# A change to a kernel

A Trainium2 kernel in raw Bass. Each change is traced through the code before it is run; then its result is given, and at the end why.

## The inputs

From the reference program:

~~~python
D_MODEL = 1024
BATCH = 1
SEQ = 512
DEPTH = 1
CHUNK = 64
N_META = 16
N_PAD = CHUNK - N_META
EPS = 1e-6
SSD_EXPAND = 2
SSD_D_INNER = SSD_EXPAND * D_MODEL
SSD_HEAD_DIM = 64
SSD_N_HEADS = SSD_D_INNER // SSD_HEAD_DIM
SSD_N_GROUPS = 8
SSD_HEADS_PER_GROUP = SSD_N_HEADS // SSD_N_GROUPS
SSD_D_STATE = 128
SSD_CONV_W = 4
SSD_CONV_DIM = SSD_D_INNER + 2 * SSD_N_GROUPS * SSD_D_STATE
SC_WIDTH = D_MODEL
SC_CONV_W = 3
N_BRANCH = 2
PEER_HEADS = 8
PEER_N_KEYS = 128
PEER_N_EXPERTS = PEER_N_KEYS * PEER_N_KEYS
PEER_D_KEY = 256
PEER_HALF = PEER_D_KEY // 2
PEER_TOPK = 16
PEER_BLOCK = CHUNK
PROJ_SIZES = (
    SSD_D_INNER,
    SSD_D_INNER,
    SSD_N_GROUPS * SSD_D_STATE,
    SSD_N_GROUPS * SSD_D_STATE,
    SSD_N_HEADS,
    SC_WIDTH,
    SC_WIDTH,
    SC_WIDTH,
    N_BRANCH * D_MODEL,
)
PROJ_TOTAL = sum(PROJ_SIZES)
MIX_WIDTH = D_MODEL
ATTN_WIDTH = MIX_WIDTH // 2
N_HEADS = 8
HEAD_DIM = ATTN_WIDTH // N_HEADS
POOL_WIDTH = MIX_WIDTH - ATTN_WIDTH
def setup_inputs(seed=0):
    out = dict(first_inputs(seed))
    for name, value in second_inputs(seed + 1).items():
        if name != "x":
            out[name + "_2"] = value
    return out
def setup_inputs(seed=0):
    import zlib
    import numpy as np
    out = dict(_drawn_inputs(seed))
    spreads = {}
    factors = {'ssd_conv_b': 3.663, 'ssd_d': 12.163, 'ssd_norm': 3.027, 'ln_ffn': 3.686}
    for name, (base, spread) in spreads.items():
        noise = np.random.default_rng([zlib.crc32(name.encode()), seed]).standard_normal(out[name].shape)
        drawn = base * np.exp(spread * noise) if base else spread * noise
        out[name] = __import__('jax').numpy.asarray(drawn.astype(out[name].dtype))
    for name, factor in factors.items():
        out[name] = (out[name] * factor).astype(out[name].dtype)
    return out
~~~

## The kernel

This version passes the check below. Parts that the changes do not touch are left out, as marked.

~~~python
import itertools
from contextlib import ExitStack
import numpy as np
import concourse.bass as bass
from concourse import mybir
F32 = mybir.dt.float32
U32 = mybir.dt.uint32
ALU = mybir.AluOpType
ACT = mybir.ActivationFunctionType
AX = mybir.AxisListType
MUL, ADD, SUB = ALU.mult, ALU.add, ALU.subtract
T = 512
NT = 4
META = 16
WSLOT = 2304
G = 8
# ... lines 17 to 30 left out
SCANS = ((0, 1), (1, 4))
GROUPS = ((0, 1), (1, 2), (2, 4))
SECOND = (("attend", 0, 2), ("attend", 2, 3), ("feed", 0, 3), ("attend", 3, 4), ("feed", 3, 4), ("out", 3, 4))
VPE = (1, 2)
VW = 1.5
SX = 1.8
# ... lines 37 to 55 left out
class Count:
    def __init__(self, sem):
        self.sem, self.n, self.names, self.counted = sem, 0, {}, False
    def up(self, *name):
        self.n += 1
        if name:
            self.names[name] = self.n
        return self.sem, 1
    def mark(self, *name):
        self.names[name] = self.n
    def at(self, *name):
        return self.sem, self.names[name] if self.counted else 1
    def last(self):
        return self.sem, self.n
    def value(self, n):
        return self.sem, n
class Waits:
    def __init__(self, e):
        self.e, self.had = e, {}
    def wait_ge(self, sem, n):
        if n > self.had.get(sem.name, 0):
            self.had[sem.name] = n
            self.e.wait_ge(sem, n)
# ... lines 79 to 82 left out
class Plan:
    def __init__(self):
        self.units, self.bank, self.slot, self.loads = [], {}, {}, []
# ... lines 86 to 89 left out
        self.use = [None] * 8
        self.p = self.v = 0.0
        self.stage = None
    def add(self, *u, p=0.0, v=0.0):
        self.units.append(u)
        self.p += p
        self.v += v
    def take(self, key, which, emptied):
        i = self.rings[which][self.turn[which] % len(self.rings[which])]
        self.turn[which] += 1
        self.hold(key, i, emptied)
    def hold(self, key, i, emptied):
        self.bank[key] = (i, self.use[i])
        self.use[i] = emptied
    def load(self, key, src, n, emptied, place=None):
# ... lines 105 to 109 left out
        old = held[k - n_] if k >= n_ else ("dve", "h2e", NT - 1) if place == "last" else None
# ... lines 111 to 114 left out
def group(t0, t1):
    nt = t1 - t0
    m0 = META if t0 == 0 else 0
    chunks = ([(0, 16, None)] if m0 else []) + [(m0 + 128 * c, 128, c) for c in range(nt)]
    return nt, m0, m0 + 128 * nt, 128 * nt, chunks
def first_column(q, back):
    return max(0, group(*SCANS[q])[1] - back)
def scan_of(s):
    return 1 if s else 0
def columns_of(s):
    t0, t1 = GROUPS[s]
    first = t0 - SCANS[scan_of(s)][0]
    return t1 - t0, 128 * (t1 - t0), 128 * first, first
def before_chunk(q, g, c):
    n = len(group(*SCANS[q])[4])
    if c >= 2:
        return g, c - 2
    return (g - 1, c + 2 * ((n - 1 - c) // 2)) if g else None
# ... lines 133 to 136 left out
def merge(pl, *streams):
    live = [[0.0, s, *x] for *x, s in ((y[1], y[2] if len(y) > 2 else 1.0, y[0]) for y in streams) if s is not None]
    while live:
        one = min(live, key=lambda x: x[0])
        p, v = pl.p, pl.v
        if next(one[1], None) is None:
            live.remove(one)
            continue
        one[0] += max(pl.p - p, pl.v - v) * one[3] + one[2]
        yield True
def until(word, step):
    for x in step:
# ... lines 149 to 151 left out
def plan_turn(pl, tag, cols):
# ... lines 153 to 155 left out
    for s in range(len(cols)):
        for half in range(2):
            pl.take(("turn", tag, s, half), ("two", "five")[half] if tag == ("ch", 1) else "lo",
# ... lines 159 to 161 left out
def plan_scan(pl, A, q, t0, t1):
    nt, m0, n, nr, chunks = group(t0, t1)
    nc_ = len(chunks)
    pl.add("phase", ("mixer", q))
    pl.stage = ("mixer", q, 0)
    yield from plan_turn(pl, ("mix", q), list(range(nt)) + ([1] if m0 else []))
# ... lines 168 to 170 left out
    else:
        pl.take(("dt", q), "lo", ("dve", "dt", q))
    pl.add("dt", q, p=nc_ * mmc(64))
    yield True
    def steps():
        pl.add("steps", q, v=2.0)
    def decay():
        if q:
            pl.hold(("cum", q), 7, ("act", "decay", q))
# ... lines 180 to 188 stand in the diff
                pl.load(("wsc", q, j, 0), A["wsc"][j, :, 0:2048], 2048, ("pe", "sprod", q, j, 1))
            elif s_ == 0:
                pl.load(("wsc", q, j, 1), A["wsc"][j, :, 2048:3072], 1024, ("pe", "sprod", q, j, 0))
            pl.take(("sprod", q, j, s_), "lo", {2: ("act", "keepx", q, j), 1: ("dve", "times", q, j),
                                                0: ("dve", "short", q, j)}[s_])
# ... lines 194 to 197 left out
    def group_units(g):
        def product(s_):
            if s_ % 2 == 0:
                pl.load(("wg", q, g, s_ // 2), A["wg"][g, s_ // 2], 2048, ("pe", "prod", q, g, s_ + 1))
            pl.take(("prod", q, g, s_), "lo", ("act", "xin", q, g, s_))
            pl.add("prod", q, g, s_, p=mmc(n))
        def zproduct(half):
            if half == 0:
                pl.load(("wg", q, g, 2), A["wg"][g, 2], 2048, ("pe", "zprod", q, g, (nt - 1) // 2))
            pl.take(("zprod", q, g, half), "lo", ("act", "z", q, g, half))
# ... lines 208 to 214 left out
    def pipeline(units, begin):
        for k in range(len(units) + 2):
            for lag in range(3):
                if 0 <= k - lag < len(units) and units[k - lag][lag] is not None:
                    units[k - lag][lag]()
            if k in begin:
# ... lines 221 to 242 stand in the diff
        def across(c):
            col, w_, k = chunks[c]
            pl.take(("outer", q, g, c), "hi", ("dve", "state", q, g, c))
            pl.add("outer", q, g, c, p=256 / 600.0)
            if k is not None:
                yield True
                pl.take(("y", q, g, c), "hi", ("dve", "yin", q, g, c))
                pl.add("y", q, g, c, p=(256 + 256 + 256) / 600.0)
                yield True
            pl.add("state", q, g, c, v=vc(256) * (3 if k is not None else 1))
# ... lines 253 to 261 stand in the diff
            if c:
                yield from across(c - 1)
    for step in range(G + 1):
        if step == 1:
            yield "clear"
        if q:
            pl.stage = ("mixer", q, step)
        lead = (group_units(step) if step < G else []) + (short_units(step - 1) if step else [])
        if step == G:
# ... lines 271 to 277 stand in the diff
    if q < 2:
        pl.stage = ("late", q)
        pl.add("ynorm", q, 1, v=nt * vc(256))
    def gate_products(j):
        pl.load(("wgate", q, j), A["wgate"][j], 2048, ("pe", "oprod", q, j, 1))
        pl.take(("oprod", q, j, 0), "hi", ("act", "gates", q, j))
# ... lines 284 to 289 left out
    for j in range(AHEAD_GATES[q] - 1):
        yield from gate_products(j)
    if q == 2:
        yield "gated"
    for i in range(4 * nt):
        pl.take(("yturn", q, i), "lo", ("act", "yturn", q, i))
        pl.add("yturn", q, i, p=0.48)
        yield True
    yield from gate_products(AHEAD_GATES[q] - 1)
    pl.stage = ("sum", q)
    for j in range(8):
        if j >= AHEAD_GATES[q]:
            yield from gate_products(j)
        pl.take(("oprod", q, j, 2), "lo", ("dve", "mg", q, j))
# ... lines 304 to 312 left out
    for hf in range(2):
        for part in range(2):
            pl.load(("wo", q, hf, part), A["wo"][hf, part], 2048, ("pe", "wo", q, hf, part, nt - 1))
            for t in range(nt):
                if part == 0:
                    pl.take(("wo", q, hf, t), "lo", ("dve", "wo", q, hf, t))
                pl.add("wo", q, hf, part, t, p=mmc(512, 4), v=part * vc(512))
                yield True
def plan_choose(pl, A, q, t0, t1, done):
    nt = t1 - t0
# ... lines 323 to 325 left out
        pl.stage = ("query", q)
    if q == 0:
        pl.rings.update(lo=(0, 1, 2), hi=(3, 4, 5))
    yield from plan_turn(pl, ("ch", q), range(nt))
# ... lines 330 to 374 left out
def plan_attend(pl, A, t0, t1):
    nt = t1 - t0
    nr = 128 * nt
    pl.add("phase", ("attend", t0))
    pl.stage = ("attend", t0)
# ... lines 380 to 398 left out
    def decay(hs):
# ... lines 400 to 402 left out
    def value(part, t):
# ... lines 404 to 458 left out
    pl.stage = ("heads", t0)
# ... lines 460 to 486 left out
    pl.stage = ("wout", t0)
# ... lines 488 to 494 left out
def plan_feed(pl, A, t0, t1, outs=()):
    nt = t1 - t0
    nr = 128 * nt
    pl.add("phase", ("feed", t0))
    pl.stage = ("feed", t0)
# ... lines 500 to 526 left out
        pl.stage = ("feed", t0, j // 6)
# ... lines 528 to 550 left out
        pl.stage = ("down", t0, hf)
# ... lines 552 to 607 left out
        yield 2 if t in VPE else 4
def make_plan(A):
# ... lines 610 to 614 left out
    def main(pl):
        scan = [plan_scan(pl, A, q, t0, t1) for q, (t0, t1) in enumerate(SCANS)]
# ... lines 617 to 623 left out
        pl.rings.update(lo=(0, 1), hi=(3, 4))
        yield from until("normed", choose[1])
        pl.stage = ("query", 1)
        yield from until("gated", sums[2])
        yield from until("scored0", choose[1])
        pl.stage = ("top", 1)
        yield from until("chosen", choose[1])
        pl.stage = ("late", 2)
        yield from merge(pl, (choose[1], 0.001), (sums[2], CY))
        pl.rings.update(lo=(0, 1, 2), hi=(3, 4, 5))
        yield from choose[2]
        for what, t0, t1 in SECOND:
# ... lines 636 to 643 left out
            elif what == "feed":
                yield from plan_feed(pl, A, t0, t1, [(a, b) for w_, a, b in SECOND if w_ == "feed" and b <= t0])
            else:
                yield from plan_out(pl, A, t0, t1)
# ... lines 648 to 657 left out
    pl = Plan()
    rows = plan_experts(pl)
    given, waits_for = 0, next(rows)
    def more():
        nonlocal given, waits_for
        if waits_for is not None and waits_for not in done:
# ... lines 664 to 670 left out
        elif x is not None:
            given += x
        return x is not None
    due, spent = 0.0, {}
    for r, stage, cost in costs(pl):
# ... lines 676 to 682 left out
        due += sum(n * max(0.0, min(spent[stage], i + 1) - max(begun, i)) for i, n in enumerate(parts))
# ... lines 684 to 687 left out
def build(nc, A, out):
    with ExitStack() as ctx:
        sem = lambda n: ctx.enter_context(nc.semaphore(n))
        sbx = lambda cx, n, s, d=F32: cx.enter_context(nc.sbuf_tensor(n, s, d))
        sb = lambda n, s, d=F32: sbx(ctx, n, s, d)
        pe, act, dve = Count(sem("pe_done")), Count(sem("act_done")), Count(sem("dve_done"))
        counts = {"pe": pe, "act": act, "dve": dve}
        landed = [sem(f"weights_landed{i}") for i in range(NW + 7)]
        gathered = [sem(f"rows_landed{i}") for i in range(NR)]
        stored = [sem(f"stored{t}") for t in range(NT)]
# ... lines 698 to 703 stand in the diff
        W = {k: vec[:, a:b] for k, (a, b) in VEC.items()}
        ident, ut, sl, neg, ones = C["ident"], C["ut"], C["sl"], C["neg"], C["ones"]
        h2 = sb("h2", [128, NT, 1024])
        wdt = sb("wdt", [128, 256])
# ... lines 708 to 727 left out
        st = sb("st", [128, G, 256])
# ... lines 729 to 731 left out
        bank = [ctx.enter_context(nc.psum_tensor(f"ps{i}", [128, 512], F32)) for i in range(6)]
# ... lines 733 to 735 left out
        M, S, CH, AT, FD = {}, {}, {}, {}, {}
# ... lines 737 to 750 left out
        def scan_parts(q):
            nt, m0, n, nr, chunks = group(*SCANS[q])
            nc_ = len(chunks)
# ... lines 754 to 756 left out
            for i in range(2):
                parts += [(f"xdt{i}", [128, 256]), (f"xw{i}", [128, 256]), (f"btm{i}", [128, 128])]
                parts += [(f"sla{i}", [128, 4, 128]), (f"cbm{i}", [128, 128]), (f"mt{i}", [128, 4, 128])]
            parts += [(k, [128, nc_, 32]) for k in ("dt", "av", "ea", "et")]
            turns_ = [(f"dD{i}", [128, 2, 128]) for i in range(2)]
            return wide_, parts, turns_, [("ac", [128, nc_, 32])], [("te", [128, nc_, 32])]
# ... lines 763 to 777 left out
        with ExitStack() as pm:
# ... lines 779 to 786 left out
            wide_, parts, turns_, ac, te = scan_parts(0)
            o = lay(m, arena, 0, [("yh", [128, 8, 256]), ("uT", [128, 8, 144]), ("scT", [128, 8, 128])])
            o = lay(m, arena, o, wide_ + parts + turns_ + ac + te)
            lay(m, arena, o - 512, [(f"sp{i}", [128, 64]) for i in range(3)])
            o = lay(S[0], arena, o, sum_parts(0) + [("mg", [128, 8, 128])])
            m = M[1] = {}
            wide_, parts, turns_, ac, te = scan_parts(1)
            after = lay(m, arena, 0, [("yh", [128, 8, 768]), ("scT", [128, 8, 384]), ("uT", [128, 8, 384])])
            aside = ("dt", "av", "ea", "et", "cbm1")
# ... lines 796 to 798 left out
            lay(m, wT, 0, ac)
# ... lines 800 to 823 left out
        with ExitStack() as pk:
# ... lines 825 to 831 left out
            for what, t0, t1 in SECOND:
                nt = t1 - t0
                nr = 128 * nt
                with ExitStack() as pa:
# ... lines 836 to 846 left out
                        if ("at", t0) in PLAIN:
                            m["rb"] = sbx(pa, f"rba_{t0}", [128, 128])
                    else:
                        m = FD[t0] = {}
                        m["hT"] = sbx(pa, f"hT2_{t0}", [128, 8, nr]) if t0 else fh
# ... lines 852 to 857 stand in the diff
                t0, t1 = SCANS[q]
                nt, m0, n, nr, chunks = group(t0, t1)
                rows = [(h2[:, t0 + t, :], 128, m0 + 128 * t, x_in[t0 + t]) for t in range(nt)]
                if m0:
                    rows.append((xm, 16, 0, meta_in))
                return rows, M[q]["uT"], W["lnmix"], sm[:, 40 + t0:40 + t0 + nt] if q else sm[:, 8:8 + len(rows)]
# ... lines 864 to 886 left out
        def y_norms(q, part):
            nt, nr, off, first = columns_of(q)
            g = slice(0, 7) if part == 0 else slice(7, 8)
            return [x[:, :, g] for x in [M[scan_of(q)]["ss"][:, first:first + nt, :]] + [S[q][f"rs{i}"] for i in range(3)]]
        def past(t):
            return lf[:, 0, :] if t == 1 else lfs[:]
        def diag_of(tag):
            if tag == ("ch", 1):
                return CH[1]["diag"]
            return M[1]["tmpx0"] if tag == ("mix", 1) else diag
        def up_of(t0, j):
            return AT[t0][f"up{j % 2}" if f"up{j % 2}" in AT[t0] else "up0"]
        def yh_of(q, c, g):
            return M[q]["yh"][:, g, 256 * c:256 * c + 256]
        pl = make_plan(A)
# ... lines 902 to 908 left out
        job_of = {u: i for i, u in enumerate(jobs)}
        consumers = ("dot", "vrow", "rows")
        narrow = NR0 + sum(2 if u[0] == "rows" else 1 for u in pl.units[:pl.units.index(("chosen", 1, 1, PIECES[1] - 1))]
                           if u[0] in consumers)
        slots, user, slot_of, before_of, value_of = [7, 5, 6, 0, 1, 2, 3, 4], {}, [], [], []
        for i in range(len(jobs)):
# ... lines 915 to 920 left out
            value_of.append(16 if user.get(s) is None else value_of[user[s]] + 16)
            user[s] = i
        def sync(e):
# ... lines 924 to 931 left out
            for u in pl.units:
                if u[0] == "load":
# ... lines 934 to 939 left out
                    slot, value = pl.slot[key]
# ... lines 941 to 947 left out
        def gpsimd(e):
            w = Waits(e)
            def gather(i):
# ... lines 951 to 959 left out
                if before_of[i] is not None:
                    old = jobs[before_of[i]]
                    w.wait_ge(*(pe.at("rows", *old[1:3], old[3] // 2) if old[0] == "row" else dve.at(*old)))
# ... lines 963 to 969 left out
            w.wait_ge(*pe.at("turn", ("mix", 0), SCANS[0][1]))
# ... lines 971 to 986 left out
        def tensor(e):
            w = Waits(e)
            def mm(o, l, r, start, stop):
                return e.matmul(o, l, r, start=start, stop=stop, skip_group_check=True)
            def ps(*key):
                i, before = pl.bank[key]
                if before is not None:
                    w.wait_ge(*counts[before[0]].at(*before[1:]))
                return bank[i]
            def weights(*key):
                slot, value = pl.slot[key]
                w.wait_ge(landed[slot], value)
                return wr[slot]
            for u in pl.units:
# ... lines 1001 to 1003 left out
                elif kind == "turn":
# ... lines 1005 to 1007 left out
                    if tag == ("mix", 0) and s == 0:
                        b = ps("turn", tag, s, 0)
# ... lines 1010 to 1012 left out
                    if tag in IDLE:
                        b = ps("turn", tag, s, 0)
                        for _ in range(IDLE[tag]):
                            mm(b[:, 0:128], ident, ident, True, True)
                    if tag in PLAIN:
                        for half in range(2):
                            b = ps("turn", tag, s, half)
# ... lines 1020 to 1032 left out
                    for half in range(2):
                        b = ps("turn", tag, s, half)
# ... lines 1035 to 1041 left out
                elif kind == "spread":
                    tag = u[1]
                    b = ps(*u)
# ... lines 1045 to 1047 left out
                elif kind == "dt":
                    q = u[1]
                    m = M[q]
                    nt, m0, n, nr, chunks = group(*SCANS[q])
                    b = ps("dt", q)
                    w.wait_ge(wdt_in, 16)
                    w.wait_ge(*act.at("turned", ("mix", q)))
                    for c, (col, w_, _) in enumerate(chunks):
# ... lines 1056 to 1059 left out
                elif kind == "decay":
                    q = u[1]
                    m = M[q]
                    nt, m0, n, nr, chunks = group(*SCANS[q])
                    b = ps("cum", q)
# ... lines 1065 to 1070 stand in the diff
                elif kind == "prod":
                    _, q, g, s_ = u
                    m = M[q]
                    n = group(*SCANS[q])[2]
                    wt = weights("wg", q, g, s_ // 2)
                    so = 1024 * (s_ % 2)
                    b = ps(*u)
# ... lines 1078 to 1082 left out
                elif kind == "zprod":
                    _, q, g, half = u
                    m = M[q]
                    nt, m0, n, nr, chunks = group(*SCANS[q])
                    wt = weights("wg", q, g, 2)
                    b = ps(*u)
# ... lines 1089 to 1094 left out
                elif kind == "sprod":
                    _, q, j, s_ = u
                    m = M[q]
                    nt, m0, n, nr, chunks = group(*SCANS[q])
# ... lines 1099 to 1101 left out
                    b = ps(*u)
# ... lines 1103 to 1106 left out
                elif kind == "back":
                    _, q, g, c = u
                    col, w_, _ = group(*SCANS[q])[4][c]
                    xg = M[q][f"xc{g % 2}"]
                    b = ps(*u)
                    w.wait_ge(*act.at("xc", q, g, 3))
# ... lines 1113 to 1123 stand in the diff
                    xg = M[q][f"xc{g % 2}"]
                    b = ps(*u)
                    mm(b[:, 0:128], xg[:, 2, col:col + 128], xg[:, 3, col:col + 128], True, True
                       ).then_inc(*pe.up(*u))
                elif kind == "outer":
                    _, q, g, c = u
                    m = M[q]
                    col, w_, _ = group(*SCANS[q])[4][c]
                    b = ps(*u)
# ... lines 1133 to 1135 left out
                elif kind == "y":
                    _, q, g, c = u
                    m = M[q]
                    col, w_, k = group(*SCANS[q])[4][c]
                    xg, dg = m[f"xc{g % 2}"], m[f"dD{g % 2}"]
                    b = ps(*u)
# ... lines 1142 to 1144 left out
                    w.wait_ge(*dve.at("mt", q, g, c))
                    w.wait_ge(*act.at("xdt", q, g, c))
                    for h in range(4):
                        mm(b[:, 64 * h:64 * h + 64], m[f"mt{c % 2}"][:, h, :], m[f"xdt{c % 2}"][:, 64 * h:64 * h + 64],
                           False, False)
                    if c or q:
                        w.wait_ge(*(dve.at("state", q, g, c - 1) if c else
                                    dve.at("state", q - 1, g, len(group(*SCANS[q - 1])[4]) - 1)))
                    mm(b[:, 256:512], xg[:, 3, col:col + 128], st[:, g, :], False, True).then_inc(*pe.up(*u))
                    pe.mark("scanned", q, g)
                elif kind == "yturn":
# ... lines 1156 to 1158 left out
                    b = ps(*u)
# ... lines 1160 to 1166 left out
                elif kind == "oprod":
                    _, q, j, k = u
                    nt, nr, off, first = columns_of(q)
                    m = M[scan_of(q)]
                    wt = weights("wgate", q, j) if k < 2 else weights("wso", q, j, k)
                    base = 1024 if k == 1 else 0
                    if k < 2:
                        src, off = m["uT"], off + group(*SCANS[scan_of(q)])[1]
                    else:
                        src, off = (S[q]["ynT"], 0) if k == 2 else (m["scT"], off)
                    b = bank[pl.bank["oprod", q, j, k - 1][0]] if k % 2 else ps(*u)
# ... lines 1178 to 1405 left out
        def scalar(e):
# ... lines 1407 to 1415 left out
            def softplus(e_, w_, l, *tag):
                w.wait_ge(*dve.at("negabs", *tag))
                e.activation(e_, l, ACT.Exp).then_inc(*act.up("sp_exp", *tag))
# ... lines 1419 to 1429 left out
            for u in pl.units:
# ... lines 1431 to 1434 left out
                elif kind == "norm":
# ... lines 1436 to 1440 left out
                    if normed is not None:
                        w.wait_ge(*dve.at("rsqrt", normed))
                    normed = tag
                    for s, (src, w_, col, landed_) in enumerate(rows):
                        if landed_ is not None:
# ... lines 1446 to 1453 left out
                elif kind == "turn":
# ... lines 1455 to 1460 left out
                    for half in range(2):
                        b = bank[pl.bank["turn", tag, s, half][0]]
                        w.wait_ge(*pe.at("turn", tag, s, half))
                        for k in range(4):
                            kk = 4 * half + k
                            e.activation(dst[:, kk, col:col + w_], b[:, 128 * k:128 * k + w_], ACT.Copy,
                                         scale=gv[:, kk:kk + 1]).then_inc(*act.up("turn", tag, s, half))
# ... lines 1468 to 1478 left out
                elif kind == "steps":
                    q = u[1]
                    m = M[q]
                    if q == 0:
                        e.activation(aneg[:], W["alog"], ACT.Exp).then_inc(*act.up("aexp"))
                    softplus(*[m[f"sp{i}"][:] for i in range(3)], "dt", q)
                elif kind == "decay":
                    q = u[1]
# ... lines 1487 to 1493 stand in the diff
                        e.activation(m["et"][:, c, :], b[:, 256 + 32 * c:288 + 32 * c], ACT.Exp
                                     ).then_inc(*act.up("decay", q))
                elif kind == "conv":
                    _, q, g, s_ = u
                    m = M[q]
                    n = group(*SCANS[q])[2]
                    x, tx = m[f"xp{xp_of[u]}"], m[f"tmpx{s_ % 2}"]
                    b = bank[pl.bank["prod", q, g, s_][0]]
                    if xp_from[u] is not None:
                        w.wait_ge(*dve.at(*xp_from[u]))
                    if q == 0:
                        e.activation(x[:, 0:3], C["zero"], ACT.Copy).then_inc(*act.up())
                    else:
                        w.wait_ge(*act.at("hist", q - 1, g, s_))
                        e.activation(x[:, 0:3], hist[:, 4 * g + s_, :], ACT.Copy).then_inc(*act.up())
                    w.wait_ge(*pe.at("prod", q, g, s_))
                    c0, c1 = (first_column(q, 3), first_column(q, 0)) if s_ == 3 else (0, 0)
                    e.activation(x[:, 3 + c0:3 + n], b[:, c0:n], ACT.Copy).then_inc(*act.up("xin", q, g, s_))
                    w.wait_ge(*act.last())
                    e.activation(hist[:, 4 * g + s_, :], x[:, n:n + 3], ACT.Copy).then_inc(*act.up("hist", q, g, s_))
# ... lines 1514 to 1516 left out
                    e.activation(tx[:, c1:n], x[:, c1:n], ACT.Copy, scale=W["convw"][:, q4:q4 + 1]
                                 ).then_inc(*act.up("tap", q, g, s_))
                elif kind == "smooth":
                    _, q, g, s_ = u
                    xg = M[q][f"xc{g % 2}"][:, s_, first_column(q, 0) if s_ == 3 else 0:]
                    w.wait_ge(*dve.at("conv", q, g, s_))
                    e.activation(xg, xg, ACT.Silu,
                                 bias=W["convb"][:, 4 * g + s_:4 * g + s_ + 1]).then_inc(*act.up("xc", q, g, s_))
                elif kind == "zkeep":
                    _, q, g, half = u
                    m = M[q]
                    nt = group(*SCANS[q])[0]
# ... lines 1529 to 1536 left out
                    if half == 0:
                        for j in range(2):
                            e.activation(m[f"dD{g % 2}"][:, j, :], ident, ACT.Copy,
                                         scale=W["dskip"][:, 2 * g + j:2 * g + j + 1]).then_inc(*act.up("dD", q, g))
                elif kind == "keepx":
                    _, q, j = u
                    n = group(*SCANS[q])[2]
                    b = bank[pl.bank["sprod", q, j, 2][0]]
                    w.wait_ge(*pe.at("sprod", q, j, 2))
                    if j:
# ... lines 1547 to 1565 stand in the diff
                    col, w_, k = group(*SCANS[q])[4][c]
                    b = bank[pl.bank["back", q, g, c][0]]
                    w.wait_ge(*pe.at("back", q, g, c))
                    old = before_chunk(q, g, c)
                    if old is not None:
                        w.wait_ge(*pe.at("outer" if group(*SCANS[q])[4][old[1]][2] is None else "y", q, *old))
                    e.activation(m[f"btm{c % 2}"][0:w_, :], b[0:w_, 256:384], ACT.Copy).then_inc(*act.up())
                    for h in range(4):
                        e.activation(m[f"xdt{c % 2}"][0:w_, 64 * h:64 * h + 64], b[0:w_, 64 * h:64 * h + 64], ACT.Copy,
                                     scale=m["dt"][0:w_, c, 4 * g + h:4 * g + h + 1]
                                     ).then_inc(*act.up("xdt", q, g, c))
# ... lines 1577 to 1589 stand in the diff
                    k = group(*SCANS[q])[4][c][2]
                    if k is not None:
                        b = bank[pl.bank["y", q, g, c][0]]
                        w.wait_ge(*pe.at("y", q, g, c))
                        for h in range(4):
                            e.activation(st[:, g, 64 * h:64 * h + 64], st[:, g, 64 * h:64 * h + 64], ACT.Copy,
                                         scale=m["et"][:, c, 4 * g + h:4 * g + h + 1]).then_inc(*act.up("stscale", *u))
# ... lines 1597 to 1599 left out
                        for h in range(4):
                            e.activation(yc[:, 64 * h:64 * h + 64], b[:, 256 + 64 * h:320 + 64 * h], ACT.Copy,
                                         scale=m["ea"][:, c, 4 * g + h:4 * g + h + 1]).then_inc(*act.up("yoff", *u))
                elif kind == "yss":
                    _, q, g, c = u
                    m = M[q]
                    k = group(*SCANS[q])[4][c][2]
# ... lines 1607 to 1616 left out
                elif kind == "yturn":
# ... lines 1618 to 1626 left out
                    for j in range(per * i, per * i + per):
                        o = nr * (j - per * i)
                        e.activation(S[q]["ynT"][:, j, :], b[:, o:o + nr], ACT.Copy, scale=W["normg"][:, j:j + 1]
# ... lines 1630 to 1643 left out
                elif kind == "query":
# ... lines 1645 to 1650 left out
                    e.activation(CH[q][f"q_sb{h % 2}"].rearrange("p a b -> p (a b)"), b[:, 0:2 * nr], ACT.Copy
                                 ).then_inc(*act.up("query", q, h))
                elif kind == "score":
# ... lines 1654 to 1657 left out
                    e.activation(CH[q]["s_sb"][:, 2 * h:2 * h + 2, :].rearrange("p a b -> p (a b)"), b[:, 0:2 * nr],
                                 ACT.Copy).then_inc(*act.up("score", q, h))
                elif kind == "chosen" and u[3] == PIECES[u[1]] - 1:
                    _, q, t, piece = u
                    w.wait_ge(*dve.at("softin", t))
                    e.activation(gate[:, t, :], gate[:, t, :], ACT.Exp).then_inc(*act.up("softexp", t))
# ... lines 1664 to 1682 left out
                elif kind == "val" and u[2]:
# ... lines 1684 to 1686 left out
                    if ("at", t0) in PLAIN:
                        w.wait_ge(*dve.at("diag", ("at", t0), 0))
                        e.activation(vt[:, t0 + t, :], b[:], ACT.Copy, scale=se[:, 9:10]).then_inc(*act.up("val", t0, t))
                    else:
                        e.activation(vt[:, t0 + t, :], b[:], ACT.Copy).then_inc(*act.up("val", t0, t))
# ... lines 1692 to 1710 left out
                elif kind == "texp":
# ... lines 1712 to 1719 left out
                    e.activation(AT[t0][f"pT{h % deep}"][:, 0:kn], b[:, 0:kn], ACT.Copy).then_inc(*act.up("texp", t, h))
                elif kind == "aturn":
# ... lines 1722 to 1725 left out
                    e.activation(AT[t0]["mx"][:, 0:4, 128 * (t - t0):128 * (t - t0) + 128],
                                 b[:].rearrange("p (k e) -> p k e", k=4), ACT.Copy).then_inc(*act.up("aturn", t))
# ... lines 1728 to 1770 left out
                elif kind == "index":
# ... lines 1772 to 1774 left out
                    e.activation(eidxT[:, t, :], b[:, 0:128], ACT.Copy).then_inc(*act.up("index", t))
                elif kind == "wturn":
                    t = u[1]
                    w.wait_ge(*dve.at("dot", t, 127))
                    before = max((x for x in VPE if x < t), default=None)
                    if t and t - 1 not in VPE:
                        w.wait_ge(*dve.at("vrow", t - 1, 127))
                    if before is not None:
                        w.wait_ge(*pe.at("wturn", before))
# ... lines 1784 to 1788 left out
                elif kind == "rows":
                    _, t, k, pair = u
                    if k % 4 == 0 and pair == 0:
                        r = k // 4
                        for z in ((0, 1) if r == 0 else (r + 1,) if r < 7 else ()):
                            w.wait_ge(*dve.at("wzset"))
                            w.wait_ge(*act.at("wturn", t))
                            before = max((x for x in VPE if x < t), default=None)
                            if z > 1 or before is not None:
                                w.wait_ge(*pe.at("rows", *((t, 4 * z - 5) if z > 1 else (before, 27 + 4 * z)), 1))
# ... lines 1799 to 1814 left out
            e.activation(sm[:, 32:33], sm[:, 33:34], ACT.Copy).then_inc(*act.up("kept"))
        def vector(e):
# ... lines 1817 to 1872 left out
            def top16(parts):
                k = [dve.n] * len(parts)
                for step in range(5):
                    r = 0 if step < 3 else 8
                    for i, (v16, i16, x) in enumerate(parts):
                        v8, i8 = v16[:, r:r + 8], i16[:, r:r + 8]
                        w.wait_ge(*dve.value(k[i]))
# ... lines 1880 to 1886 left out
            for u in pl.units:
# ... lines 1888 to 1917 left out
                elif kind == "steps":
                    q = u[1]
                    m = M[q]
                    nt, m0, n, nr, chunks = group(*SCANS[q])
                    dt, av, te, ac = m["dt"], m["av"], m["te"], m["ac"]
# ... lines 1923 to 1929 left out
                    for c, (col, w_, _) in enumerate(chunks):
                        w.wait_ge(*pe.at("dt", q, len(chunks) - 1))
# ... lines 1932 to 1935 left out
                    e.tensor_copy(flat(dt), flat(av)).then_inc(*dve.up())
                    then()
                    e.tensor_tensor(av[:], dt[:], bmid(aneg[:], len(chunks)), MUL).then_inc(*dve.up("av", q))
                elif kind == "decay":
                    q = u[1]
                    te, ac = M[q]["te"], M[q]["ac"]
                    chunks = group(*SCANS[q])[4]
                    b = bank[pl.bank["cum", q][0]]
                    w.wait_ge(*pe.at("cum", q))
                    for c, (col, w_, _) in enumerate(chunks):
                        e.tensor_copy(ac[0:w_, c, :], b[0:w_, 32 * c:32 * c + 32]).then_inc(*dve.up())
                    then()
                    for c, (col, w_, _) in enumerate(chunks):
                        e.tensor_tensor(te[0:w_, c, :], b[0:w_, 256 + 32 * c:288 + 32 * c], ac[0:w_, c, :], SUB
                                        ).then_inc(*dve.up("te", q))
                elif kind == "conv":
                    _, q, g, s_ = u
                    m = M[q]
                    n = group(*SCANS[q])[2]
# ... lines 1955 to 1966 left out
                elif kind == "times":
                    _, q, j = u
                    m = M[q]
                    nt, m0, n, nr, chunks = group(*SCANS[q])
# ... lines 1971 to 1990 left out
                elif kind == "short":
                    _, q, j = u
                    m = M[q]
                    nr = group(*SCANS[q])[3]
# ... lines 1995 to 1998 left out
                elif kind == "xdt":
                    _, q, g, c = u
                    m = M[q]
                    col, w_, k = group(*SCANS[q])[4][c]
                    w.wait_ge(*act.at("xdt", q, g, c))
                    w.wait_ge(*act.at("decay", q))
                    old = before_chunk(q, g, c)
                    if old is not None:
                        w.wait_ge(*pe.at("outer", q, *old))
                    e.tensor_tensor(m[f"xw{c % 2}"][0:w_, :].rearrange("p (h e) -> p h e", h=4),
                                    m[f"xdt{c % 2}"][0:w_, :].rearrange("p (h e) -> p h e", h=4),
                                    b3(m["te"][0:w_, c, 4 * g:4 * g + 4], 64), MUL).then_inc(*dve.up("xw", q, g, c))
                elif kind == "cb":
                    _, q, g, c = u
# ... lines 2013 to 2018 stand in the diff
                    then()
                    e.tensor_tensor(m[f"mt{c % 2}"], m[f"mt{c % 2}"], bmid(m[f"cbm{c % 2}"], 4), MUL
                                    ).then_inc(*dve.up("mt", q, g, c))
                elif kind == "state":
                    _, q, g, c = u
                    m = M[q]
                    k = group(*SCANS[q])[4][c][2]
                    b2 = bank[pl.bank["outer", q, g, c][0]]
                    w.wait_ge(*pe.at("outer", q, g, c))
                    if k is None:
# ... lines 2029 to 2039 left out
                elif kind == "ynorm":
# ... lines 2041 to 2046 left out
                    for c in range(nt):
                        yv = M[scan_of(q)]["yh"][:, g0:g0 + gn, 256 * (first + c):256 * (first + c) + 256]
# ... lines 2049 to 2161 left out
                elif kind == "qk" and ("at", u[1]) in PLAIN:
# ... lines 2163 to 2166 left out
                    w.wait_ge(*dve.at("spread", ("at", t0)))
# ... lines 2168 to 2173 left out
                elif kind == "pool":
# ... lines 2175 to 2191 left out
                        e.tensor_copy(up[:, 16:16 + nr], b[:, 0:nr]).then_inc(*dve.up("up", t0, j))
# ... lines 2193 to 2202 left out
                    av = wb[(j + 1) % 2]
# ... lines 2204 to 2300 left out
                    e.tensor_copy((AT if tag[0] == "at" else FD)[tag[1]]["rb"][:], bank[pl.bank[u][0]][:, 0:128]
                                  ).then_inc(*dve.up(*u))
# ... lines 2303 to 2308 left out
                elif kind == "fT":
# ... lines 2310 to 2313 left out
                    if ("fd", t0) in PLAIN:
                        b0 = bank[pl.bank["gu", t0, j, 0][0]]
                        w.wait_ge(*pe.at("gu", t0, j, 0))
                        w.wait_ge(*dve.at("spread", ("fd", t0)))
# ... lines 2318 to 2332 left out
                elif kind == "out":
                    t0 = u[1]
                    nt = FD[t0]["hT"].shape[2] // 128
                    slot, value = pl.slot["fing", t0]
                    if t0 == NT - 1:
                        w.wait_ge(*act.at("half squares", ("out", t0)))
                        w.wait_ge(landed[slot], value)
# ... lines 2340 to 2351 left out
                    w.wait_ge(landed[slot], value)
# ... lines 2353 to 2448 left out
        for u in pl.units:
            if u[0] in ("conv", "times"):
# ... lines 2451 to 2453 left out
                if len(mine) > 2:
                    old = mine[-3]
# ... lines 2456 to 2536 left out
def kernel(**inputs):
# ... lines 2538 to 2541 left out
    A = {k: nc.dram_tensor("in_" + k, a.shape, F32, kind="ExternalInput").ap() for k, a in arrays.items()}
# ... lines 2543 to 2546 left out
~~~

## The check

Each version is built for the chip and then run in the instruction-level simulator with its race detector on. The run must end, and the outputs must be finite and agree with the reference within bounds. A version can fail by a data race, a semaphore race, a deadlock, NaN or inf, wrong values, a read of memory that it has not written, or a refusal by the build. The simulator fills memory that was never written with NaN and refuses most reads of bytes that still belong to an earlier tile.

## Change 1, to the kernel above

~~~diff
--- before.py
+++ after.py
@@ -180,9 +180,12 @@
         else:
             pl.take(("cum", q), "lo", ("act", "decay", q))
         pl.add("decay", q, p=nc_ * 0.1, v=0.5)
-    def first_slopes():
-        for c in range(2):
-            pl.add("slopes", q, 0, c)
+    def first_spreads():
+        for i in range(2):
+            spread(i)
+    def spread(i):
+        if i < nt * G:
+            pl.add("cumspread", q, i // nt, nc_ - nt + i % nt)
     def short_units(j):
         def product(s_):
             if s_ == 2:
@@ -221,22 +224,16 @@
                 begin[k]()
             yield True
     def scan(g):
-        def slopes(c):
-            if c < nc_ and chunks[c][2] is not None:
-                pl.add("slopes", q, g, c)
         def inside(c):
             col, w_, k = chunks[c]
             pl.take(("back", q, g, c), "hi", ("act", "xdt", q, g, c))
             pl.add("back", q, g, c, p=0.36)
             yield True
-            if k is not None:
-                pl.take(("seg", q, g, c), "hi", ("act", "seg", q, g, c))
-                pl.add("seg", q, g, c, p=512 / 600.0)
             pl.add("xdt", q, g, c, v=vc(256))
             yield True
             if k is not None:
                 pl.add("expseg", q, g, c)
-                slopes(c + 2)
+                spread(nt * g + c - (nc_ - nt) + 2)
                 pl.take(("cb", q, g, c), "hi", ("dve", "cbm", q, g, c))
                 pl.add("cb", q, g, c, p=128 / 600.0, v=vc(128) + vc(512))
                 yield True
@@ -253,9 +250,6 @@
             if k is not None:
                 yield True
                 pl.add("yss", q, g, c)
-        if g or not q:
-            slopes(0)
-            slopes(1)
         for c in range(nc_ + 1):
             if c < nc_:
                 yield from inside(c)
@@ -271,7 +265,7 @@
             pl.add("ynorm", q, 0, v=vc(1792))
         if step == 1 and q == 0:
             pl.add("xnorm")
-        yield from merge(pl, (pipeline(lead, {} if step else {1: steps, 3: decay, 5: first_slopes} if q else {1: steps, 3: decay}), 0.001), (scan(step - 1) if step else None, SX))
+        yield from merge(pl, (pipeline(lead, {} if step else {1: steps, 3: decay, 5: first_spreads}), 0.001), (scan(step - 1) if step else None, SX))
     pl.add("phase", ("scanned", q))
 def plan_sum(pl, A, q):
     nt, nr, off, first = columns_of(q)
@@ -698,6 +692,8 @@
         x_in = [sem(f"x_landed{t}") for t in range(NT)]
         meta_in, con_in, vec_in, wdt_in = sem("meta_landed"), sem("con_landed"), sem("vec_landed"), sem("wdt_landed")
         wpl_in, wsm_in = sem("wpl_landed"), sem("wsm_landed")
+        cum_kept, cum_spread = sem("cum_kept"), [sem(f"cum_spread{i}") for i in range(2)]
+        cum_rows = [nc.dram_tensor(f"cum_rows{q}", (b - a, 32 * 128), F32, kind="Internal").ap() for q, (a, b) in enumerate(SCANS)]
         con = sb("con", [128, NCON])
         vec = sb("vec", [128, NVEC])
         C = {k: con[:, a:b] for k, (a, b) in CON.items()}
@@ -852,6 +848,11 @@
                         m["fT"] = sbx(pa, f"fT_{t0}", [128, 22, nr])
                         if ("fd", t0) in PLAIN:
                             m["rb"] = sbx(pa, f"rbf_{t0}", [128, 128])
+        def spread_of(q, g, c):
+            nt = SCANS[q][1] - SCANS[q][0]
+            i = nt * g + c - (len(group(*SCANS[q])[4]) - nt)
+            before = sum(G * (b - a) // 2 for a, b in SCANS[:q])
+            return i, i % 2, 16 * (before + i // 2 + 1)
         def turn_args(tag):
             kind, q = tag
             if kind == "mix":
@@ -1065,6 +1066,7 @@
                     w.wait_ge(*dve.at("av", q))
                     for c, (col, w_, _) in enumerate(chunks):
                         mm(b[0:w_, 32 * c:32 * c + 32], ut[0:w_, 0:w_], m["av"][0:w_, c, :], True, True)
+                    mm(b[0:32 * nt, 384:512], m["av"][:, len(chunks) - nt:, :].rearrange("p c h -> p (c h)"), ut, True, True)
                     for c, (col, w_, _) in enumerate(chunks):
                         x = mm(b[:, 256 + 32 * c:288 + 32 * c], ones[0:w_, :], m["av"][0:w_, c, :], True, True)
                     x.then_inc(*pe.up("cum", q))
@@ -1113,11 +1115,6 @@
                     for s_ in range(3):
                         x = e.transpose(b[0:w_, 128 * s_:128 * s_ + 128], xg[:, s_, col:col + w_], ident)
                     x.then_inc(*pe.up(*u))
-                elif kind == "seg":
-                    _, q, g, c = u
-                    b = ps(*u)
-                    w.wait_ge(*act.at("slopes", q, g, c))
-                    mm(b[:], sl, M[q][f"sla{c % 2}"].rearrange("p a b -> p (a b)"), True, True).then_inc(*pe.up(*u))
                 elif kind == "cb":
                     _, q, g, c = u
                     col = group(*SCANS[q])[4][c][0]
@@ -1487,7 +1484,12 @@
                     m = M[q]
                     chunks = group(*SCANS[q])[4]
                     b = bank[pl.bank["cum", q][0]]
+                    nt = SCANS[q][1] - SCANS[q][0]
                     w.wait_ge(*dve.at("te", q))
+                    e.activation(m["cbm0"][0:32 * nt, :], b[0:32 * nt, 384:512], ACT.Copy).then_inc(*act.up("cumrows", q))
+                    w.wait_ge(*act.at("cumrows", q))
+                    e.dma_start(cum_rows[q].rearrange("c (h i) -> (c h) i", h=32), m["cbm0"][0:32 * nt, :]
+                                ).then_inc(cum_kept, 16)
                     for c, (col, w_, _) in enumerate(chunks):
                         e.activation(m["ea"][0:w_, c, :], m["ac"][0:w_, c, :], ACT.Exp).then_inc(*act.up())
                         e.activation(m["te"][0:w_, c, :], m["te"][0:w_, c, :], ACT.Exp).then_inc(*act.up())
@@ -1547,19 +1549,16 @@
                         w.wait_ge(*dve.at("short", q, j - 1))
                     c0 = first_column(q, 2)
                     e.activation(M[q]["tmpy"][:, c0:n], b[:, c0:n], ACT.Copy).then_inc(*act.up(*u))
-                elif kind == "slopes":
+                elif kind == "cumspread":
                     _, q, g, c = u
-                    m = M[q]
-                    w.wait_ge(*dve.at("av", q))
-                    old = before_chunk(q, g, c)
-                    if old is not None and group(*SCANS[q])[4][old[1]][2] is not None:
-                        w.wait_ge(*pe.at("seg", q, *old))
-                    elif c == 0:
-                        w.wait_ge(*act.at("decay", q))
-                    for h in range(4):
-                        e.activation(m[f"sla{c % 2}"][:, h, :], ut, ACT.Copy,
-                                     scale=m["av"][:, c, 4 * g + h:4 * g + h + 1]
-                                     ).then_inc(*act.up("slopes", q, g, c))
+                    i, k, _ = spread_of(q, g, c)
+                    nt = SCANS[q][1] - SCANS[q][0]
+                    w.wait_ge(cum_kept, 16 * (q + 1))
+                    if i > 1:
+                        w.wait_ge(*act.at("seg", q, (i - 2) // nt, c - i % nt + (i - 2) % nt))
+                    e.dma_start(M[q][f"sla{k}"].rearrange("p a b -> p (a b)"),
+                                cum_rows[q][i % nt, 512 * g:512 * g + 512].partition_broadcast(128)
+                                ).then_inc(cum_spread[k], 16)
                 elif kind == "xdt":
                     _, q, g, c = u
                     m = M[q]
@@ -1577,13 +1576,19 @@
                 elif kind == "expseg":
                     _, q, g, c = u
                     m = M[q]
-                    b = bank[pl.bank["seg", q, g, c][0]]
-                    w.wait_ge(*pe.at("seg", q, g, c))
+                    _, k, value = spread_of(q, g, c)
+                    fall = m[f"sla{k}"]
+                    w.wait_ge(*act.at("decay", q))
+                    w.wait_ge(cum_spread[k], value)
+                    for h in range(4):
+                        e.activation(fall[:, h, :], fall[:, h, :], ACT.Relu, scale=-1.0,
+                                     bias=m["ac"][:, c, 4 * g + h:4 * g + h + 1]).then_inc(*act.up("fall", q, g, c))
                     old = before_chunk(q, g, c)
                     if old is not None and group(*SCANS[q])[4][old[1]][2] is not None:
                         w.wait_ge(*pe.at("y", q, *old))
-                    e.activation(m[f"mt{c % 2}"].rearrange("p a b -> p (a b)"), b[:], ACT.Exp
-                                 ).then_inc(*act.up("seg", q, g, c))
+                    w.wait_ge(*act.at("fall", q, g, c))
+                    e.activation(m[f"mt{c % 2}"].rearrange("p a b -> p (a b)"), fall.rearrange("p a b -> p (a b)"), ACT.Exp,
+                                 scale=-1.0).then_inc(*act.up("seg", q, g, c))
                 elif kind == "state":
                     _, q, g, c = u
                     m = M[q]
@@ -2013,6 +2018,7 @@
                     m = M[q]
                     b = bank[pl.bank["cb", q, g, c][0]]
                     w.wait_ge(*pe.at("cb", q, g, c))
+                    w.wait_ge(cum_kept, 16 * (q + 1))
                     then()
                     e.tensor_tensor(m[f"cbm{c % 2}"], b[:, 0:128], ut, MUL).then_inc(*dve.up("cbm", q, g, c))
                     w.wait_ge(*act.at("seg", q, g, c))
~~~

### Trace

**Step 1. Hunks in order.**
- Planner: `first_slopes` becomes `first_spreads`. `spread(i)` adds `("cumspread", q, i // nt, nc_ - nt + i % nt)`.
- `scan`: the `slopes` calls, the `seg` unit and its "hi" bank go. `spread(nt*g + c - (nc_-nt) + 2)` follows `expseg`.
- `pipeline`: both scans now begin with `{1: steps, 3: decay, 5: first_spreads}`.
- Build: new semaphores `cum_kept` and `cum_spread[0..1]`, and DRAM tensors `cum_rows[q]` of shape (nt, 4096).
- `spread_of` gives index, slot and semaphore value.
- PE: an extra matmul into `cum` columns 384:512, and `seg` removed.
- ACT decay: copy to `cbm0`, then a DMA to DRAM.
- ACT: `slopes` becomes a broadcast DMA into `sla{k}`. `expseg` becomes a Relu with bias `ac`, then an Exp from `sla` to `mt`.
- DVE `cb`: a wait on `cum_kept`.

**Step 2. Is the arithmetic the same?**
The old `seg` was `sl` against `ut` scaled by `av`, a sum of `av` between row j and column i. The new row is `av.T @ ut`, so out[(c h), i] is the sum of av[k] over k ≤ i, the same cumulative sum that `ut.T @ av` puts in `ac`. The Relu forms max(0, ac[j] - cum[i]). With av negative and i ≥ j this is ac[j] - cum[i], and Exp with scale -1 gives exp(cum[i] - cum[j]). For i < j it gives exp(0) = 1, and `cbm`, multiplied by `ut`, masks it. The formula holds as long as `ac` still holds the cumulative sums.

**Step 3. Do the bank columns collide?**
q=0 has chunks (0,16,None) and (16,128,0), so nc_=2 and nt=1. Columns used are 0:64, 256:320 and 384:512, with 32 output partitions. q=1 has nc_=3 and nt=3, using 0:96, 256:352 and 384:512, with 96 partitions. All lie in one 2 KiB bank. Each matmul is a complete group with start True. The Trainium skill's PSUM page says that a start clears bits, not data, so earlier finished results stay. ACT reads after `w.wait_ge(*dve.at("te", q))`, which follows `pe.at("cum", q)`, so neither PE nor DVE is still in the bank on its account. The layout stands.

**Step 4. DRAM write and `cbm0`.**
The copy ups `cumrows`, ACT waits for it, and the DMA then reads [32*nt, 128]. The DRAM view "c (h i) -> (c h) i" has the same shape. Could DVE overwrite `cbm0` during the DMA? `w.wait_ge(cum_kept, 16 * (q + 1))` stands before the `cbm` write. For q=0 the value is 16 and for q=1 it is 32. ACT itself waited for 16 before its first spread of q=0, so the two DMAs never share the count in flight. Every spread waits for `cum_kept` before reading DRAM, which orders write and read.

**Step 5. Slots and values of the spreads.**
q=0: i=g, c=1. i=0 has slot 0 and value 16; i=1 has slot 1 and value 16; i=2 has slot 0, value 32, and waits on seg (0, 0, 1). i=7 has slot 1 and value 64. Four DMAs per slot agree with `before` = 4 for q=1.
q=1: i=0 has value 16*(4+0+1)=80. i=5 is g=1, c=2, slot 1, value 112, and waits on seg (1, 1, 0), since (5-2)//3=1 and c-2+0=0. i=23 is g=7, c=2, slot 1, value 16*(4+11+1)=256.
The seg of i-2 is issued just before the spread in the ACT stream, so the self-wait can finish. One DMA is in flight per slot semaphore, because that seg already waited for the previous value.

**Step 6. Is a spread ever missing or late?**
`first_spreads` runs at k=5 of step 0, after `decay` at k=3. In q=0 the `expseg` of chunk 1 calls spread(g+2), and i=8 is dropped by `i < nt * G`. In q=1 the last calls ask for 24 and 25 and are dropped. Each `expseg` has exactly one spread ahead of it, so nothing hangs.

**Step 7. First use of the `sla` and `cbm0` bytes in q=1.**
ACT waits on `cumrows`, which is its own latest increment, so its earlier accesses are complete before the DMAs. Where `M[1]`'s parts fall against `S[0]` depends on lines left out. The earlier version already wrote `sla` in the same step 0.

**Step 8. How long does `ac` live now?**
Before, `ac` was read only in decay, by the `te` subtraction and by the `ea` Exp. Now `bias=m["ac"][:, c, 4 * g + h:4 * g + h + 1]` is read at every `expseg`, up to g=7 in the last step. `scan_parts` returns `ac` and `te` as separate lists, so that they can be placed apart. For q=0, `wide_ + parts + turns_ + ac + te` gives `ac` its own arena bytes, after which come the sum parts. The `sp` tiles start at `o - 512`, and softplus uses them before decay. The q=0 scan keeps its `ac`.
For q=1 the line is `lay(m, wT, 0, ac)`. Those 3*32 = 96 columns sit at the start of `wT`, while `aside = ("dt", "av", "ea", "et", "cbm1")` names other small tiles and not `ac`. The diff does not move it.

**Step 9. Who else writes `wT`?**
The only printed unit of matching name is `wturn`, on ACT. It waits for `dve.at("dot", t, 127)`, and for t > 0 on `vrow` of t-1 or on `pe` `wturn` of an earlier tile. Such waits fit one buffer reused by every token tile. The write itself is in lines 1784 to 1788, left out, so the target is inferred from the name. Printed waits of `wturn` name nothing of the scan: no `seg`, no `fall`.

**Step 10. Does `wturn` of tile 0 fall inside scan 1?**
Expert work is merged by stage, and `plan_scan` sets `pl.stage = ("mixer", q, step)` only `if q`. That makes each of the nine steps of scan 1 a separate place for expert rows. Only tile 0 can have been chosen by then, and its order is 128 dots, `wturn`, then `vrow`. Decay is in step 0, so the old `ac` was dead before a transpose landed in `wT`. With the new reads, an `expseg` after `wturn` takes expert weights as bias in place of cumulative sums. Relu(weight - cum[i]) is finite, so exp(-that) is finite too, but is exp(cum[i]) in size instead of exp(cum[i]-cum[j]). The exact position of `wturn` is in omitted lines.

**Step 11. Race or wrong value?**
Writer and reader are both on ACT. The next bias read after `wturn` has no wait of its own on it. Each `conv` has `w.wait_ge(*act.last())`, four in each step but the last, which covers it in many interleavings. An unordered read is possible, while stale contents are met on every such schedule.

**Step 12. Weighing.**
Formula, banks, DMA ordering, counts and slots hold. The fault expected is the extended life of `ac` over `wT` in scan 1, giving finite but wrong decay factors for tiles 1 to 3. A race on the same bytes ranks second. The doubt is the unprinted `wturn` write and its place in the plan.

Verdict before the run: it gives wrong values (chance of passing: 27 in 100).

### Result

The version passed the check.

## Why change 1 passed

A near version failed with a data race:

~~~text
PsumBankConflict: PSUM bank conflict (core 0): DVE READ(ps1) and the earlier Activation READ(ps1) both use PSUM bank 1, partitions 0-31, and nothing orders them: the earlier instruction is Activation instruction #38 and engine DVE is only synchronized with Activation instructions through #36.
Prior Instruction I-10315 : ACT Activation wait:S[pe_done]>=11 out=[dt.float32@arena_set+7921:[[18144, 32], [1, 128]]] in=[dt.float32@ps1_set+384:[[512, 32], [1, 128]], 0, 1, 0] func=ActivationFunctionType.Copy  update:S[act_done]++1
[cut]
~~~

From that version to this one:

~~~diff
--- before.py
+++ after.py
@@ -1486,10 +1486,9 @@
                     b = bank[pl.bank["cum", q][0]]
                     nt = SCANS[q][1] - SCANS[q][0]
-                    w.wait_ge(*pe.at("cum", q))
+                    w.wait_ge(*dve.at("te", q))
                     e.activation(m["cbm0"][0:32 * nt, :], b[0:32 * nt, 384:512], ACT.Copy).then_inc(*act.up("cumrows", q))
                     w.wait_ge(*act.at("cumrows", q))
                     e.dma_start(cum_rows[q].rearrange("c (h i) -> (c h) i", h=32), m["cbm0"][0:32 * nt, :]
                                 ).then_inc(cum_kept, 16)
-                    w.wait_ge(*dve.at("te", q))
                     for c, (col, w_, _) in enumerate(chunks):
                         e.activation(m["ea"][0:w_, c, :], m["ac"][0:w_, c, :], ACT.Exp).then_inc(*act.up())
~~~

The extra matmul puts the row sums into columns 384:512 of the `cum` bank, which DVE also reads in `decay` for `ac` and `te`. ACT's new copy `e.activation(m["cbm0"][0:32 * nt, :], b[0:32 * nt, 384:512], ACT.Copy)` is thus a second engine's read of that bank. The columns differ, but the PSUM page says two engines collide on a bank × quadrant at any address, reads against reads included.

`w.wait_ge(*dve.at("te", q))`, now placed before the copy, keeps it right. `te` is counted on DVE's last read of the bank, so ACT enters only after DVE has left. PE is covered too, since DVE waited for `pe.at("cum", q)`.

The near version waited only for `pe.at("cum", q)` there, and the `te` wait came after the DMA. Its message names the pair: DVE READ(ps1) against an Activation Copy from `ps1_set+384` with `wait:S[pe_done]>=11`. 32 partitions fit q=0, where nt=1. Both engines were released by the same PE event. That failure was reported by the simulator; on a chip (not run) the page gives `PSUM_COLLISION` and mostly wrong reader data.

The row spreads hold by `cum_kept`, the per-slot `cum_spread` values and the `seg` wait before slot reuse.

The trace in hindsight. Step 10 went wrong. Step 9 had inferred a write to `wT` from the unit name `wturn` alone, and said itself that the write is not printed. Step 10 then assumed that this write falls between `decay` and a later `expseg` of scan 1, and step 12 made its expected fault out of two guesses, though it named them as its doubt. The printed code shows `lay(m, wT, 0, ac)`, `VPE = (1, 2)` and the waits of `wturn` and `rows`; none gives a destination or a position. That should have left an open risk, with the verdict on the printed lines. The pass shows no harm to `ac` in this schedule, but not which unprinted fact protects it. The race that step 11 called possible and step 12 ranked second was not reported either.

Step 3 did reach the deciding line, but never said that DVE's read alone would conflict with ACT's, nor that without this wait both would follow the same PE event. The recounts of slots and values in step 5 hold.

To carry over. When a change adds a read of a PSUM bank by a second engine, check that it waits for the other reader's last access to that bank and quadrant, or that the other reader waits for it, not only that both wait for the matmul, even if the columns differ. Do not rest a failure verdict on a buffer write inferred from a unit's name.
